# A change to a kernel

A Trainium2 kernel in raw Bass. Each change is traced through the code before it is run; then its result is given, and at the end why.

## The inputs

From the reference program:

~~~python
D_MODEL = 1024
BATCH = 1
SEQ = 512
DEPTH = 1
N_META = 16
GLA_H = 4
GLA_DK = D_MODEL // 2 // GLA_H
GLA_DV = D_MODEL // GLA_H
GLA_LR = 16
GLA_TAU = 16.0
GLA_CHUNK = 64
DSA_H = 16
DSA_DH = D_MODEL // DSA_H
DSA_Q_LORA = D_MODEL // 4
DSA_KV_LAT = D_MODEL // 8
IDX_H = 8
IDX_D = 64
TOPK_MAX = 256
QBLK = 128
ML_H = 4
ML_DK = D_MODEL // 2 // ML_H
ML_DV = D_MODEL // ML_H
ML_CONV = 4
ML_CHUNK = 64
T5_BUCKETS = 32
T5_MAX_DIST = 128
D_FF = 4 * D_MODEL
EPS = 1e-6
NEG = -1e30
COL_SPLITS = (
    GLA_H * GLA_DK, GLA_H * GLA_DK, GLA_H * GLA_DV, GLA_H * GLA_DV, GLA_LR,
    DSA_Q_LORA, DSA_KV_LAT, IDX_D, IDX_H,
    ML_H * ML_DK, ML_H * ML_DK, ML_H * ML_DV, ML_H * ML_DV, ML_H, ML_H,
    D_MODEL, D_MODEL, D_MODEL,
)
N_COLS = sum(COL_SPLITS)
kernel_name = "hybrid_gla_dsa_mlstm_trunk"
~~~

The reference program's inputs, by name, type and shape:

~~~text
x: float32 [1, 512, 1024]
meta_tokens: float32 [16, 1024]
t5_bias: float32 [32, 16]
g_pre_mix: float32 [1, 1024]
w_in: float32 [1, 1024, 9696]
b_in: float32 [1, 9696]
w_gla_a2: float32 [1, 16, 512]
b_gla_a: float32 [1, 512]
g_gla_head: float32 [1, 256]
w_br_gla: float32 [1, 1024, 1024]
g_dsa_q: float32 [1, 256]
w_dsa_uq: float32 [1, 256, 2048]
w_idx_q: float32 [1, 256, 512]
g_dsa_kv: float32 [1, 128]
w_dsa_uv: float32 [1, 16, 128, 64]
idx_ln_g: float32 [1, 64]
idx_ln_b: float32 [1, 64]
w_br_dsa: float32 [1, 1024, 1024]
ml_conv: float32 [1, 4, 1024]
ml_f_bias: float32 [1, 4]
g_ml_head: float32 [1, 256]
w_br_ml: float32 [1, 1024, 1024]
w_out: float32 [1, 1024, 1024]
g_post_mix: float32 [1, 1024]
g_pre_mlp: float32 [1, 1024]
w_up: float32 [1, 1024, 4096]
w_down: float32 [1, 4096, 1024]
g_post_mlp: float32 [1, 1024]
~~~

## The kernel

This version passes the check below. Parts that the changes do not touch are left out, as marked.

~~~python
import concourse.bass as bass
from concourse import mybir
from contextlib import ExitStack
FP32 = mybir.dt.float32
F32R = mybir.dt.float32r
BF16 = mybir.dt.bfloat16
U32 = mybir.dt.uint32
ACT = mybir.ActivationFunctionType
ALU = mybir.AluOpType
D = 1024
SEQ = 512
META = 16
# ... lines 13 to 15 left out
KT = D // P
QT = SEQ // P
HEADS = 4
DK = D // 2 // HEADS
DV = D // HEADS
DSA_H = 16
IDX_H = 8
TOPK = 128
FF = 4 * D
FT = FF // P
# ... lines 26 to 34 left out
BIAS_AT = [368, 256, 128, 0]
# ... lines 36 to 93 left out
        self.kind, self.m, self.kt, self.both, self.rhs, self.off, self.width = kind, m, kt, both, rhs, off, width
def plan():
    chunks, tiles = [], {}
    state = {"done": 0, "slot": 0, "freed": [0, 0]}
    def tile(name, use, new=0, kind="F", **k):
# ... lines 99 to 133 left out
    for m in range(2):
        feature(f"gb{m}", "w_in", C_GATE + D + m * P)
    c = chunk("w_idx_q", 0, 512, 2)
    for m in range(4):
        tile(f"iq{m}", [c], int(m == 3), kind="F", m=P, kt=2, both=False, rhs="cq", off=m * P, width=512)
# ... lines 139 to 143 left out
    def gate(name):
        m = int(name[2:])
        feature(name, "w_in", (C_MO if name[:2] == "mo" else C_GATE + D) + m * P)
# ... lines 147 to 187 left out
    for h in range(HEADS):
# ... lines 189 to 191 left out
        else:
            gates("tc", C_GATE + 2 * D, 0, 2)
        if h + 1 < HEADS:
            all_values(f"mv{h + 1}", C_MV + (h + 1) * DV)
    gates("tc", C_GATE + 2 * D, 2, 8)
    for m in range(8):
        feature(f"yc{m}", "w_br_ml", m * P, rhs="y")
    for hf in range(2):
# ... lines 200 to 207 left out
    for hf in range(2):
        for n in range(FT // 2):
            c = chunk("w_down", hf * 512, 512, 2, 2 * n)
            tile(f"down{hf}_{n}", [c], 1, kind="O")
            state["slot"] ^= 1
            state["freed"][tiles[f"down{hf}_{n}"].slot] -= 1
# ... lines 214 to 228 left out
def build(nc, a, line, scratch, rows, out):
    chunks, real, tl = plan()
    ctx = ExitStack()
    with ctx:
# ... lines 233 to 266 left out
        (table, L, PT, PTm, kvT, kvn, kvm, keep, low, psm, prec, q4, qlat, S, top8, rl, wi, stage) = region(YO, [
# ... lines 268 to 271 left out
            ("top8", [P, 8], FP32), ("rl", [P, 2, ALL], FP32), ("wi", [P, QT, IDX_H], FP32), ("stage", [P, SEQ], FP32)])
# ... lines 273 to 277 left out
        kn, hsel, qmask, wtail, qtail = region(LO, [
            ("kn", [P, ALL], FP32), ("hsel", [IDX_H, P], FP32), ("qmask", [P, META], FP32), ("wtail", [P, META], FP32),
            ("qtail", [P, IDX_H // 2 * META], FP32)])
# ... lines 281 to 286 left out
        X, Xm, grow, junk, brow, ss = region(QO, [
            ("X", [P, QT, D], FP32), ("Xm", [META, D], FP32), ("grow", [P, D], FP32), ("junk", [P, D], FP32),
# ... lines 289 to 292 left out
        (sgate, gtmp, vb, qh, kh, vh, vm, AT, ATm, sqo, rso, on, km) = region(AO, [
            ("sgate", [P, 2, SEQ], FP32), ("gtmp", [P, 2, SEQ], FP32), ("vb", [P, D], FP32),
# ... lines 295 to 297 left out
        BO = AO + (2 * SEQ * 2 + D + 2 * SEQ + 2 * ALL + 2 * QT * DV + 2 * DV + QT * SEQ + SEQ + 2 * SEQ + SEQ + 2 * SEQ + 2 * P) * 4
# ... lines 299 to 317 left out
        UO = NO + 2 * KT * SEQ * 4
        (U,) = region(UO, [("U", [P, FT, SEQ], FP32)])
        xn, dg = region(UO, [("xn", [P, QT, D], FP32), ("dg", [P, QT, P], FP32)])
        uh, ul, rrow = region(XO, [("uh", [P, 4, SEQ], F32R), ("ul", [P, 4, SEQ], F32R), ("rrow", [P, SEQ], FP32)])
        gains, jk, ssf, hres = region(UO + FT * SEQ * 4, [
            ("gains", [P, 2, D], FP32), ("jk", [P, SEQ], FP32), ("ssf", [P, 3, QT, 2], FP32),
            ("hres", [P, QT, D], FP32)])
        def gate_store(m):
            return [vh[:, 0, 0:2, :].rearrange("p a b -> p (a b)"), vh[:, 0, 2:4, :].rearrange("p a b -> p (a b)"),
                    kh[:, 0, 0:SEQ], qh[:, 0, :], vb[:, 0:SEQ], vb[:, SEQ:D], AT[:, 0, :], AT[:, 1, :]][m]
        def Ls(v):
            return L[:, v % 6, :] if v % 6 < 4 else rl[:, v % 6 - 4, :]
        GP = [ctx.enter_context(nc.psum_tensor(f"GP{i}", [P, 1024], FP32)) for i in range(2)]
        PA = [ctx.enter_context(nc.psum_tensor(f"PA{i}", [P, 1024], FP32)) for i in range(2)]
        def bank(i):
            return PA[i // 2][:, (i % 2) * SEQ:(i % 2 + 1) * SEQ]
        def halves(ps, n=P):
            return ps[0:n, :].rearrange("p (a b) -> p a b", a=2)[:, :, 0:HALF]
        def two(t, n=P):
            return t[0:n, 0:ALL].rearrange("p (a b) -> p a b", a=2)
        def accumulators(name, hf, t):
            pair = GP if hf else PA
            return pair[t // 2][:, (t % 2) * SEQ:(t % 2 + 1) * SEQ]
# ... lines 341 to 345 left out
        act_c, dve_c, pool_c = sem("act_chain"), sem("dve_chain"), sem("pool_chain")
# ... lines 347 to 376 left out
        ld_h, ld_g, tok_done, o_ss, h_ok, n_ok = sem("ld_h"), sem("ld_g"), sem("tok_done"), sem("o_ss"), sem("h_ok"), sem("n_ok")
        nt_ps, nh_ok, nl_ok = sem("nt_ps"), sem("nh_ok"), sem("nl_ok")
        h0_ss, g0_ok, dg_ok, rr_ps, rr_ok = sem("h0_ss"), sem("g0_ok"), sem("dg_ok"), sem("rr_ps"), sem("rr_ok")
        d0_ss, d0_ok = sem("d0_ss"), sem("d0_ok")
        U_ok, uh_ok, ul_ok, fin, out_done = sem("U_ok"), sem("uh_ok"), sem("ul_ok"), sem("fin"), sem("out_done")
# ... lines 382 to 384 left out
        SCORES = (QT - 1) * IDX_H
# ... lines 386 to 397 left out
        def _(sp):
# ... lines 399 to 401 left out
            for c in real:
# ... lines 403 to 417 left out
                if 6 <= c["r"] < 14:
                    sp.wait_ge(line_out, 16)
                    r_ = 16 * (c["r"] - 6)
                    sp.dma_start(scratch[r_:r_ + 16, :, 0:LINE], line.unsqueeze(0).broadcast_to([16, DSA_H, LINE])).then_inc(line_rep, 16)
# ... lines 422 to 443 left out
                if c["src"] == "w_down" and c["c0"] == 0 and c["k0"] == 0:
                    sp.wait_ge(h_ok, 2 * QT)
                    sp.dma_start(gains[:, 0, :], a["g_post_mlp"].broadcast_to([P, D])).then_inc(ld_g, 16)
            for t in range(QT):
                for hf in range(2):
                    sp.wait_ge(fin, 2 * t + hf + 1)
                    sp.dma_start(out[0, t * P:(t + 1) * P, hf * SEQ:(hf + 1) * SEQ],
                                 hres[:, t, hf * SEQ:(hf + 1) * SEQ]).then_inc(out_done, 16)
            sp.wait_ge(out_done, 16 * 2 * QT)
        @block.gpsimd
        def _(pool):
            nc.gpsimd.memset(grow[:, 0:3 * D // 4], 0.0).then_inc(grow_zero, 1)
# ... lines 456 to 479 left out
            nc.gpsimd.tensor_copy(sel[:, :].rearrange("p (h q) -> p h q", q=META),
                                  ident[0:META, 0:META].unsqueeze(1).broadcast_to([META, IDX_H, META])).then_inc(masks, 1)
            pool.wait_ge(masks, 3 + len(LEVELS))
            for c in real:
# ... lines 484 to 490 left out
                for at in range(0, n, PIECE):
                    to = min(at + PIECE, n)
                    part = nc.gpsimd.tensor_tensor(lo[:, at:to], src[:, at:to], hi[:, at:to].bitcast(FP32), ALU.subtract)
                part.then_inc(split_done, 1)
        @block.scalar
        def _(act):
            n = [0]
            def seq(ins):
                n[0] += 1
                ins.then_inc(act_c, 1)
                act.wait_ge(act_c, n[0])
            def lnexp():
                nc.scalar.preload_act_table_set("natural_log_exp_and_others")
            def inv_root(t, src, width, wait=False, add=True):
                seq(nc.scalar.activation(t, src, ACT.Ln, bias=eps[0:t.shape[0], :] if add else 0.0, scale=1.0 / width))
                return nc.scalar.activation(t, t, ACT.Exp, scale=-0.5)
# ... lines 507 to 518 left out
            def input_norm(t):
# ... lines 520 to 522 left out
                seq(nc.scalar.activation(junk[0:n_, :], src, ACT.Square, accum_out=ss[0:n_, t:t + 1]))
                inv_root(ss[0:n_, t:t + 1], ss[0:n_, t:t + 1], D, wait=True).then_inc(rs_ok, 1)
# ... lines 525 to 545 left out
            def gate_b(m):
                nc.scalar.activation(mix[:, m, :], ready(f"gb{m}")[:, 0:SEQ], ACT.Identity, bias=cc("gate", 8 + m)).then_inc(gfree[tl[f"gb{m}"].slot], 1)
            for k in range(2):
                nc.scalar.activation(cq[:, k, :], ready(f"cq{k}")[:, 0:SEQ], ACT.Identity, bias=cc("cq", k)).then_inc(gfree[tl[f"cq{k}"].slot], 1)
            whole("cq0")
            whole("cq1")
            nc.scalar.activation(sq[:, :, :], cq[:, :, :], ACT.Square).then_inc(cqsq, 1)
            nc.scalar.activation(two(ki), halves(ready("ik")), ACT.Identity, bias=cc("ik")).then_inc(gfree[tl["ik"].slot], 1)
            act.wait_ge(ssq_ps, 1)
            inv_root(rq[:, :], PA[0][:, 0:SEQ], 2 * P).then_inc(rq_ok, 1)
            nc.scalar.activation(two(small), halves(ready("small")), ACT.Identity, bias=cc("small")).then_inc(gfree[tl["small"].slot], 1)
            act.wait_ge(xc_ok, 1)
            nc.scalar.activation(sqk[:, :], xc[:, :], ACT.Square).then_inc(xcsq, 1)
            nc.scalar.activation(two(ckv), halves(ready("ckv")), ACT.Identity, bias=cc("ckv")).then_inc(gfree[tl["ckv"].slot], 1)
# ... lines 560 to 562 left out
            nc.scalar.activation(sqk[:, :], ckv[:, :], ACT.Square).then_inc(kvsq, 1)
# ... lines 564 to 572 left out
            nc.scalar.activation(wi[:, 0:QT - 1, :], PA[0][:, WIO:WIO + (QT - 1) * IDX_H].rearrange("p (t h) -> p t h", h=IDX_H),
                                 ACT.Copy, scale=IDX_H ** -0.5).then_inc(kvn_ok, 1)
            def hold_in(m):
                if m:
                    act.wait_ge(hold_out, 16 * m)
                nc.scalar.activation(stage[:, :], ready(f"mo{m}")[:, 0:SEQ], ACT.Identity, bias=cc("mo", m)).then_inc(gfree[tl[f"mo{m}"].slot], 1)
# ... lines 579 to 581 left out
            def query(h):
                nc.scalar.activation(qlat[:, h, :], ready(f"uq{h}")[:, 0:SEQ], ACT.Copy, scale=-float(P) ** -0.5).then_inc(gfree[tl[f"uq{h}"].slot], 1)
            for m in range(4):
                nc.scalar.activation(qi[:, m, :], ready(f"iq{m}")[:, 0:SEQ], ACT.Copy, scale=0.125).then_inc(gfree[tl[f"iq{m}"].slot], 1)
            for m in range(4):
                whole(f"iq{m}")
            nc.scalar.activation(qtail[:, :].rearrange("p (k q) -> p k q", q=META), qi[:, :, TILE_AT[QT]:SEQ], ACT.Copy).then_inc(qtail_ok, 1)
            for v in range(SCORES):
                r, w = TILE_ROWS[1 + v // IDX_H], TILE_KEYS[1 + v // IDX_H]
# ... lines 591 to 610 left out
            def exps(v):
# ... lines 612 to 614 left out
                nc.scalar.activation(Ls(v)[0:r, 0:w], Ls(v)[0:r, 0:w], ACT.Exp, bias=low[0:r, v:v + 1], scale=-1.0,
                                     accum_out=psm[0:r, v:v + 1]).then_inc(p_exp, 1)
            def normalised(g):
# ... lines 618 to 620 left out
                for v in (2 * g, 2 * g + 1):
                    nc.scalar.activation(Ls(v)[0:r, 0:w], Ls(v)[0:r, 0:w], ACT.Copy, scale=prec[0:r, v:v + 1]).then_inc(p_nrm_a, 1)
# ... lines 623 to 672 left out
            act.dma_start(vb[:, :], a["b_in"][0:1, C_GV:C_GV + D].broadcast_to([P, D])).then_inc(ld_a, 16)
            act.wait_ge(a2_zero, 1)
            act.dma_start(a2[32:32 + META, :], a["w_gla_a2"][0]).then_inc(ld_a, 16)
            def gate_of(h):
                ps = ready(f"gg{h}")
# ... lines 678 to 680 left out
                nc.scalar.activation(two(gch), halves(ps), ACT.Abs, bias=cc("a2", h)).then_inc(gg_a, 1)
                act.wait_ge(gg_a, h + 1)
                seq(nc.scalar.activation(gch[:, :], gch[:, :], ACT.Exp, scale=-1.0))
                nc.scalar.activation(gch[:, :], gch[:, :], ACT.Ln, bias=1.0).then_inc(gg_l, 1)
            def level(h, l):
                k = len(LEVELS) * h + l
                act.wait_ge(lv_w, k + 1)
                nc.scalar.activation(E[:, :], E[:, :], ACT.Exp, scale=1.0 / 16.0).then_inc(lv_e, 1)
            def off(h):
# ... lines 690 to 693 left out
                nc.scalar.activation(QQ[:, :], g0[:, META:ALL], ACT.Exp, scale=1.0 / 16.0).then_inc(od_e, 1)
                nc.scalar.activation(gf[:, :], g0[:, META - 1::P], ACT.Exp, scale=1.0 / 16.0).then_inc(od_e, 1)
                seq(nc.scalar.activation(gt[:, :], g0[:, META - 1::P], ACT.Copy, scale=1.0 / 16.0))
                nc.scalar.activation(KHt[:, 0:META], g0[:, 0:META], ACT.Exp, bias=gt[:, 0:1], scale=-1.0 / 16.0).then_inc(od_e, 1)
                for j in range(3):
                    nc.scalar.activation(KHt[:, META + j * P:META + (j + 1) * P], g0[:, META + j * P:META + (j + 1) * P],
                                         ACT.Exp, bias=gt[:, j + 1:j + 2], scale=-1.0 / 16.0).then_inc(od_e, 1)
# ... lines 701 to 709 left out
            def head_norm(k, src):
                nc.scalar.activation(sqo[:, :, :], src, ACT.Square).then_inc(av_sq, 1)
                act.wait_ge(av_ss, k + 1)
                inv_root(rso[:, :], bank(2), DV).then_inc(av_rs, 1)
            def raw(h, v):
                m = 2 * h + v
                ps = ready(f"gr{m}")
                if h:
                    act.wait_ge(silu_ok, 2 * h)
                nc.scalar.activation(gtmp[:, v, :], ps[:, 0:SEQ], ACT.Identity, bias=cc("gr", m)).then_inc(gfree[tl[f"gr{m}"].slot], 1)
# ... lines 720 to 726 left out
            def gate_in(name, at, m):
                ps = ready(f"{name}{m}")
                nc.scalar.activation(gate_store(m), ps[:, 0:SEQ], ACT.Identity, bias=cc("gate", at + m)).then_inc(gfree[tl[f"{name}{m}"].slot], 1)
# ... lines 730 to 781 left out
            act.dma_start(vb[:, :], a["b_in"][0:1, C_MV:C_MV + D].broadcast_to([P, D])).then_inc(ld_v, 16)
# ... lines 783 to 785 left out
            seq(nc.scalar.activation(lf, lf, ACT.Exp, scale=-1.0))
            nc.scalar.activation(lf, lf, ACT.Ln, bias=1.0).then_inc(fl_ok, 1)
            def conv_in(h, q):
                k = 2 * h + q
                ps = ready(f"m{'qk'[q]}{h}")
# ... lines 791 to 793 left out
                nc.scalar.activation(zc[:, 3:3 + ALL].rearrange("p (a b) -> p a b", a=2), halves(ps), ACT.Identity,
                                     bias=cc(f"m{'qk'[q]}", h)).then_inc(gfree[tl[f"m{'qk'[q]}{h}"].slot], 1)
# ... lines 796 to 807 left out
            def maxima(h):
# ... lines 809 to 816 left out
                nc.scalar.activation(Wt[:, :], Mt[:, :], ACT.Exp, bias=uTt[:, h:h + 1], scale=-1.0).then_inc(w_ok, 1)
            def floor_of(h):
                act.wait_ge(em_in, 16 * (h + 1))
                nc.scalar.activation(emn[:, :], emn[:, :], ACT.Exp).then_inc(em_ok, 1)
            def decay(h, j):
# ... lines 822 to 824 left out
                nc.scalar.activation(Wd[:, j % 2, 0:d], Md[:, at:at + d], ACT.Exp, bias=uT[:, j, h:h + 1], scale=-1.0).then_inc(w_ok, 1)
                if j < QT - 1:
                    nc.scalar.activation(Wd[:, j % 2, d:SEQ - at], Mb[:, at + d:SEQ], ACT.Exp, bias=uT[:, j, h:h + 1],
                                         scale=-1.0).then_inc(w_ok, 1)
# ... lines 829 to 843 left out
            def head_squares(h):
                act.wait_ge(av_ps, HEADS + h + 1)
                nc.scalar.activation(sqo[:, :, :], PA[0][:, :].rearrange("p (a b) -> p a b", a=2), ACT.Square).then_inc(av_sq, 1)
                act.wait_ge(dn_ok, h + 1)
                nc.scalar.activation(gtmp[:, 1, :], gtmp[:, 0, :], ACT.Square, scale=(2 * EPS) ** 0.5).then_inc(dn_sq, 1)
            def head_root(h):
                act.wait_ge(av_ss, HEADS + h + 1)
                inv_root(rso[:, :], bank(2), DV, add=False).then_inc(av_rs, 1)
# ... lines 852 to 892 left out
            act.dma_start(hres[:, :, :], a["x"][0].rearrange("(t p) d -> p t d", p=P)).then_inc(ld_h, 16)
            for n_, g_ in enumerate(["g_post_mix", "g_pre_mlp"]):
                act.dma_start(gains[:, n_, :], a[g_].broadcast_to([P, D])).then_inc(ld_g, 16)
# ... lines 896 to 898 left out
            def first_half(k, t, src):
                seq(nc.scalar.activation(jk[:, :], src, ACT.Square, accum_out=ssf[:, k, t, 0:1]))
                return nc.scalar.activation(ssf[:, k, t, 0:1], ssf[:, k, t, 0:1], ACT.Identity, bias=eps[:, :], scale=1.0 / D)
            def root(k, t, src):
                seq(nc.scalar.activation(jk[:, :], src, ACT.Square, accum_out=ssf[:, k, t, 1:2]))
                seq(nc.scalar.activation(ssf[:, k, t, 0:1], ssf[:, k, t, 1:2], ACT.Ln, bias=ssf[:, k, t, 0:1], scale=1.0 / D))
                return nc.scalar.activation(ssf[:, k, t, 0:1], ssf[:, k, t, 0:1], ACT.Exp, scale=-0.5)
            act.wait_ge(gemm_done, tl["out0_3"].val)
            for t in range(QT):
                first_half(0, t, accumulators("out", 0, t)).then_inc(h0_ss, 1)
            def projected(t):
                act.wait_ge(tok_done, t + 1)
                act.wait_ge(h0_ss, t + 1)
                root(0, t, accumulators("out", 1, t)).then_inc(o_ss, 1)
            def high_norm(t):
                for hf in range(2):
                    act.wait_ge(nt_ps, 2 * t + hf + 1)
                    nc.scalar.activation(nh[:, 4 * hf:4 * hf + 4, t * P:(t + 1) * P],
                                         accumulators("out", hf, t).rearrange("p (f n) -> p f n", n=P), ACT.Copy).then_inc(nh_ok, 1)
            def residual(t):
                act.wait_ge(h_ok, 2 * t + 1)
                seq(first_half(1, t, hres[:, t, 0:SEQ]))
                if t == QT - 1:
                    high_norm(t)
                act.wait_ge(h_ok, 2 * t + 2)
                seq(root(1, t, hres[:, t, SEQ:D]))
                nc.scalar.activation(dg[:, t, :], ident[:, :], ACT.Copy, scale=ssf[:, 1, t, 0:1]).then_inc(dg_ok, 1)
            projected(0)
            projected(1)
            residual(0)
            high_norm(0)
            projected(2)
# ... lines 931 to 938 stand in the diff
                if k >= 4:
                    act.wait_ge(gemm_done, tl[f"down{(k - 4) // FT}_{(k - 4) % FT // 2}"].val)
                nc.scalar.activation(uh[:, k % 4, :], U[:, k % FT, :], ACT.Copy).then_inc(uh_ok, 1)
            for m in range(FT):
                whole(f"up{m}")
                nc.scalar.activation(U[:, m, :], U[:, m, :], ACT.Square).then_inc(U_ok, 1)
                if m >= FT - 4:
                    hidden_high(m - FT + 4)
            for k in range(4, 2 * FT):
                hidden_high(k)
                if k == FT + 3:
                    for t in range(QT):
                        first_half(2, t, accumulators("down", 0, t)).then_inc(d0_ss, 1)
            for t in range(QT):
                act.wait_ge(tok_done, QT + t + 1)
                act.wait_ge(d0_ss, t + 1)
                root(2, t, accumulators("down", 1, t)).then_inc(o_ss, 1)
        @block.vector
        def _(dve):
            n = [0]
            def seq(ins):
                n[0] += 1
                ins.then_inc(dve_c, 1)
                dve.wait_ge(dve_c, n[0])
            def ready(name):
                t = tl[name]
                dve.wait_ge(gemm_done, t.val)
                return GP[t.slot]
            def whole(name):
                dve.wait_ge(gfree[tl[name].slot], tl[name].freed)
            def twice(out_, meta, signal):
                nc.vector.tensor_copy(out_.rearrange("p (a b) -> p a b", a=2),
                                      meta.unsqueeze(1).broadcast_to([meta.shape[0], 2, META])).then_inc(signal, 1)
            tt, ts, stt = nc.vector.tensor_tensor, nc.vector.tensor_scalar, nc.vector.scalar_tensor_tensor
            nc.vector.memset(brow[:, :], 0.0).then_inc(row_zero, 1)
            nc.vector.memset(ones[:, :], 1.0).then_inc(ones_ok, 1)
            nc.vector.memset(grow[:, 3 * D // 4:D], 0.0).then_inc(grow_zero, 1)
# ... lines 976 to 980 left out
            def input_scaled(t):
                dve.wait_ge(rs_ok, t + 1)
                dve.wait_ge(ld_x[t], 16)
                if t == QT:
                    stt(Xm[:, :], Xm[:, :], ss[0:META, QT:QT + 1], GP[1][0:META, :], ALU.mult, ALU.mult).then_inc(xn_ok, 1)
                elif t == 0:
                    for c in (slice(0, SEQ), slice(SEQ, D)):
                        dve.wait_ge(gain_ps, 1 + c.start // SEQ)
                        ins = stt(X[:, t, c], X[:, t, c], ss[:, t:t + 1], GP[1][:, c], ALU.mult, ALU.mult)
                    ins.then_inc(xn_ok, 1)
                else:
                    stt(X[:, t, :], X[:, t, :], ss[:, t:t + 1], GP[1][:, :], ALU.mult, ALU.mult).then_inc(xn_ok, 1)
            def input_low(t):
                if t == QT:
                    dve.wait_ge(xh_ok, KT + 1)
                    tt(xl[:, :, 0:META], PA[1][:, 0:KT * META].rearrange("p (k m) -> p k m", m=META),
# ... lines 997 to 1000 left out
                for hf in range(2):
                    dve.wait_ge(xh_ok, 2 * t + hf + 1)
                    c = slice(META + t * P, META + (t + 1) * P)
                    tt(xl[:, 4 * hf:4 * hf + 4, c], bank(2 * (t % 2) + hf).rearrange("p (f n) -> p f n", n=P),
# ... lines 1005 to 1019 left out
            for k in range(2):
                seq(stt(cq[:, k, :], cq[:, k, :], cc("dq", k), rq[:, :], ALU.mult, ALU.mult))
            seq(nc.vector.tensor_copy(cqh[:, :, :], cq[:, :, :]))
            tt(cql[:, :, :], cq[:, :, :], cqh[:, :, :].bitcast(FP32), ALU.subtract).then_inc(cqs_ok, 1)
            dve.wait_ge(ssq_ps, 2)
            whole("ik")
            stt(two(xc), halves(PA[0]), -1.0 / P, two(ki), ALU.mult, ALU.add).then_inc(xc_ok, 1)
            dve.wait_ge(rk_ok, 1)
            dve.wait_ge(xc_ok, 1)
            seq(stt(kn[:, :], xc[:, :], cc("ig"), rk[:, :], ALU.mult, ALU.mult))
            ts(kn[:, :], kn[:, :], cc("ib"), None, ALU.add).then_inc(kn_ok, 1)
            dve.wait_ge(rk_ok, 2)
            stt(kvT[:, :], ckv[:, :], cc("dkv"), rk[:, :], ALU.mult, ALU.mult).then_inc(kvT_ok, 1)
            dve.wait_ge(masks, 3 + len(LEVELS))
            nc.vector.tensor_copy(hsel[:, :].rearrange("h (two k q) -> h two k q", two=2, q=META),
                                  ident[0:IDX_H, 0:IDX_H].rearrange("h (k two) -> h two k", two=2).unsqueeze(3).broadcast_to([IDX_H, 2, IDX_H // 2, META])).then_inc(tail_sel, 1)
            nc.vector.tensor_reduce(out=qmask[:, :], in_=ident[:, :].rearrange("p (m q) -> p q m", q=META),
                                    axis=mybir.AxisListType.X, op=ALU.add).then_inc(tail_sel, 1)
            dve.wait_ge(kvn_ok, 3)
            dve.wait_ge(tail_sel, 2)
            stt(wtail[:, :], PA[0][:, WTO:WTO + META], IDX_H ** -0.5, qmask[:, :], ALU.mult, ALU.mult).then_inc(wtail_ok, 1)
            def topk(i, rounds):
# ... lines 1042 to 1044 left out
                for r in rounds:
                    if r == 0:
                        seq(tt(S[0:n_, i - 1, own], S[0:n_, i - 1, own], later_neg[0:n_, META:META + n_], ALU.add))
                    if r < TOPK // 8:
                        seq(nc.vector.max(top8[0:n_, :], sc))
                        seq(nc.vector.match_replace(sc, top8[0:n_, :], sc, MARK))
                    if r == TOPK // 8:
                        seq(ts(keep[0:n_, i - 1, 0:w], sc, MARK / 2, BIG, ALU.is_gt, ALU.mult))
                        tt(keep[0:n_, i - 1, own], keep[0:n_, i - 1, own], later_big[0:n_, META:META + n_], ALU.max).then_inc(keep_ok, 1)
            order = [(t, r) for t in range(1, QT + 1) for r in range(ROUNDS)]
            beside, rest = order[:SCORES - IDX_H], order[SCORES - IDX_H:]
            for v in range(SCORES):
                i, h = 1 + v // IDX_H, v % IDX_H
# ... lines 1058 to 1061 left out
                else:
                    dve.wait_ge(sc_acc, v)
                    stt(S[0:n_, i - 1, 0:w], rl[0:n_, v % 2, 0:w], wi[0:n_, i - 1, h:h + 1], S[0:n_, i - 1, 0:w],
                        ALU.mult, ALU.add).then_inc(sc_acc, 1)
                if v >= IDX_H:
                    tile_, r = beside[v - IDX_H]
                    dve.wait_ge(sc_acc, tile_ * IDX_H)
# ... lines 1069 to 1076 left out
            def logits(v):
# ... lines 1078 to 1081 left out
                if i < QT:
                    r, w = TILE_ROWS[i], TILE_KEYS[i]
                    lg, bias = bank(v % 2)[0:r, 0:w], table[0:r, h, BIAS_AT[i]:BIAS_AT[i] + w]
                else:
                    dve.wait_ge(tail_in, 16 * DSA_H)
                    r, w = P, ALL
                    lg, bias = PA[0][:, 0:w], table4[:, h, :]
                nc.vector.tensor_tensor_reduce(out=Ls(v)[0:r, 0:w], in0=lg, in1=bias, scale=1.0, scalar=3e38, op0=ALU.add,
                                               op1=ALU.min, accum_out=low[0:r, v:v + 1]).then_inc(lg_mn, 1)
# ... lines 1091 to 1094 left out
            def normalised(g):
# ... lines 1096 to 1098 left out
                seq(nc.vector.reciprocal(prec[0:r, 2 * g:2 * g + 2], psm[0:r, 2 * g:2 * g + 2]))
# ... lines 1100 to 1121 left out
            for m in range(KT):
                dve.wait_ge(yh_b, m + 1)
                tt(yl[:, m, :], bank(m % 4), yh[:, m, :].bitcast(FP32), ALU.subtract).then_inc(yl_b, 1)
            nc.vector.memset(a2[:, :], 0.0).then_inc(a2_zero, 1)
            for m in range(KT):
                dve.wait_ge(gb_sig, m + 1)
                tt(mix[:, m, :], mix[:, m, :], ready(f"yb{m}")[:, 0:SEQ], ALU.mult).then_inc(gfree[tl[f"yb{m}"].slot], 1)
# ... lines 1129 to 1135 left out
            def values(name, h, part):
                if part < 2:
                    t = tl[f"{name}{h}{'AB'[part]}"]
                    ps = ready(f"{name}{h}{'AB'[part]}")
                    tt(vh[:, h % 2, 2 * part:2 * part + 2, :], ps[:, 0:2 * DV].rearrange("p (t n) -> p t n", t=2),
                       vb[:, h * DV:(h + 1) * DV].unsqueeze(1).broadcast_to([P, 2, DV]), ALU.add).then_inc(gfree[t.slot], 1)
                    return
                ps = ready(f"{name}{h}M")
                dve.wait_ge(f16_ok, 2)
                stt(vm[0:2 * META, h % 2, :], vb[0:2 * META, h * DV:(h + 1) * DV], first16[:, :], ps[0:2 * META, 0:DV], ALU.mult, ALU.add).then_inc(gfree[tl[f"{name}{h}M"].slot], 1)
            def q_in(h):
                ts(qh[:, h % 2, :], ready(f"gq{h}")[:, 0:SEQ], cc("gq", h), DK ** -0.5, ALU.add, ALU.mult).then_inc(gfree[tl[f"gq{h}"].slot], 1)
            def k_in(h):
                ts(two(kh[:, h % 2, :]), halves(ready(f"gk{h}")), cc("gk", h), None, ALU.add).then_inc(gfree[tl[f"gk{h}"].slot], 1)
            def forget(h):
                ps = ready(f"gg{h}")
                g0 = G[:, h % 2, :]
                dve.wait_ge(gg_l, h + 1)
                ts(two(g0), halves(ps), cc("a2", h), 0.0, ALU.add, ALU.min).then_inc(gfree[tl[f"gg{h}"].slot], 1)
            def forget_sums(h):
                g0 = G[:, h % 2, :]
                whole(f"gg{h}")
                seq(tt(gch[:, :], g0, gch[:, :], ALU.subtract))
                nc.vector.tensor_tensor_scan(g0[:, 0:META], ones[:, 0:META], gch[:, 0:META], 0.0, ALU.mult, ALU.add)
                for i in range(QT):
                    s0 = slice(META + i * P, META + (i + 1) * P)
                    ins = nc.vector.tensor_tensor_scan(g0[:, s0], ones[:, :], gch[:, s0], 0.0, ALU.mult, ALU.add)
# ... lines 1163 to 1166 left out
            def lv_write(h, l):
# ... lines 1168 to 1175 left out
                tt(E[:, 0:SEQ // 2].rearrange("p (n b) -> p n b", b=B), up, mid, ALU.subtract)
                tt(E[:, SEQ // 2:SEQ].rearrange("p (n b) -> p n b", b=B), mid, lo_, ALU.subtract).then_inc(lv_w, 1)
            def lv_mul(h, l):
# ... lines 1179 to 1186 left out
                tt(QL[:, k % 2, :].rearrange("p (n b) -> p n b", b=B), uq, E[:, 0:SEQ // 2].rearrange("p (n b) -> p n b", b=B), ALU.mult)
                if k:
                    dve.wait_ge(lv_qk, k)
                tt(lo_, lk, E[:, SEQ // 2:SEQ].rearrange("p (n b) -> p n b", b=B), ALU.mult).then_inc(lv_qk, 1)
# ... lines 1191 to 1207 left out
            def off(h):
                dve.wait_ge(od_e, 6 * h + 6)
                seq(tt(KHt[:, :], KHt[:, :], kh[:, h % 2, 0:ALL - P], ALU.mult))
                twice(km[:, h % 2, 0:2 * META], KHt[:, 0:META], km_ok)
                tt(QQ[:, :], QQ[:, :], qh[:, h % 2, :], ALU.mult).then_inc(od_q, 1)
# ... lines 1213 to 1220 left out
            def sum_squares(k):
                dve.wait_ge(av_sq, k + 1)
                tt(sqo[:, 0, :], sqo[:, 0, :], sqo[:, 1, :], ALU.add).then_inc(sum_sq, 1)
            def scaled(k, gname, src):
                dve.wait_ge(av_rs, k + 1)
                for v in range(2):
                    stt(on[:, v, :], src(v), cc(gname, v), rso[:, :], ALU.mult, ALU.mult).then_inc(on_ok, 1)
            def silus(h):
                for v in range(2):
                    m = 2 * h + v
                    dve.wait_ge(sg_ok, m + 1)
                    tt(sgate[:, v, :], gtmp[:, v, :], sgate[:, v, :], ALU.mult).then_inc(silu_ok, 1)
            def branch_out(base, h):
                dve.wait_ge(on_ok, base + 2 * h + 2)
                for v in range(2):
# ... lines 1236 to 1239 left out
                    tt(on[:, v, :], on[:, v, :], sgate[:, v, :], ALU.mult).then_inc(y_ok, 1)
            def low_parts(base, h):
                for v in range(2):
                    m = 2 * h + v
                    dve.wait_ge(ms_ok, base + m + 1)
                    tt(yl[:, m, :], on[:, v, :], yh[:, m, :].bitcast(FP32), ALU.subtract).then_inc(yl_b, 1)
# ... lines 1246 to 1298 left out
            def mixing(branch, name):
                for m in range(KT):
# ... lines 1301 to 1304 left out
                    tt(gtmp[:, m % 2, :], ready(f"{name}{m}")[:, 0:SEQ], gate_store(m), ALU.mult).then_inc(gfree[tl[f"{name}{m}"].slot], 1)
                    whole(f"{name}{m}")
                    tt(mix[:, m, :], mix[:, m, :], gtmp[:, m % 2, :], ALU.add).then_inc(mix_ok, 1)
                    if branch:
                        dve.wait_ge(ms_ok, 16 + m + 1)
                        tt(mixl[:, m, :], mix[:, m, :], mixh[:, m, :].bitcast(FP32), ALU.subtract).then_inc(yl_b, 1)
# ... lines 1311 to 1322 left out
            seq(ts(bcum, bcum, col[GR, ROWS["fb"]:ROWS["fb"] + 1], None, ALU.add))
            nc.vector.memset(fbias, 0.0).then_inc(ms_d, 1)
            dve.wait_ge(fl_ok, 1)
            seq(ts(bcum, bcum, 0.0, None, ALU.min))
            seq(tt(lf, bcum, lf, ALU.subtract))
            dve.wait_ge(M_one, 1)
            seq(nc.vector.tensor_tensor_scan(bcum, M, lf, 0.0, ALU.mult, ALU.add))
            seq(tt(u, u, bcum, ALU.subtract))
            twice(um, u[:, SEQ:ALL], u_ok)
            seq(nc.vector.tensor_tensor_scan(M, u, u, 0.0, ALU.max, ALU.max))
            stt(bcum, bcum, -1.0, M, ALU.mult, ALU.subtract).then_inc(M_ok, 1)
# ... lines 1334 to 1341 left out
            stt(later_t[:, :], later_bigT[0:2 * META, 0:META], first16[:, :], later_bigT[0:2 * META, META:2 * META], ALU.mult, ALU.add).then_inc(ml_c, 1)
            dve.wait_ge(ml_c, 3)
            dve.wait_ge(ld_v, 16)
            def conv(h, q):
# ... lines 1346 to 1351 left out
                seq(ts(cv[:, :], zc[:, 0:ALL], w(0), None, ALU.mult))
                for tap in range(1, 4):
                    ins = stt(cv[:, :], zc[:, tap:tap + ALL], w(tap), cv[:, :], ALU.mult, ALU.add)
                    if tap < 3:
                        seq(ins)
                ins.then_inc(cv_ok, 1)
            def conv_mul(h, q):
# ... lines 1359 to 1361 left out
                if q == 0:
                    stt(qh[:, h % 2, :], cv[:, META:ALL], DK ** -0.5, sgc[:, META:ALL], ALU.mult, ALU.mult).then_inc(qk_ok, 1)
                else:
                    tt(kh[:, h % 2, :], cv[:, :], sgc[:, :], ALU.mult).then_inc(qk_ok, 1)
                    dve.wait_ge(qk_ok, 2 * h + 2)
                    twice(km[:, h % 2, 0:2 * META], kh[:, h % 2, SEQ:ALL], km_ok)
            def masked(h):
                dve.wait_ge(mb_ok, 16 * (h + 1))
                tt(Md[:, :], Mb[:, :], later[:, :], ALU.add)
                tt(Mt[:, :], Mb[0:2 * META, SEQ - META:SEQ], later_t[:, :], ALU.add).then_inc(md_ok, 1)
            def weights_of(h, j):
# ... lines 1373 to 1377 left out
                tt(AT[:, j, 0:w], b[:, 0:w], Wd[:, j % 2, 0:w], ALU.mult).then_inc(at_ok, 1)
                if j == QT - 1:
                    tt(ATt[0:2 * META, :], b[0:2 * META, SEQ - META:SEQ], Wt[:, :], ALU.mult).then_inc(at_ok, 1)
            def denominator(h):
                dve.wait_ge(av_ps, HEADS + h + 1)
                dve.wait_ge(em_ok, h + 1)
                seq(tt(gtmp[:, 0, :], bank(3), emn[:, :], ALU.max))
                stt(gtmp[:, 0, :], bank(3), -1.0, gtmp[:, 0, :], ALU.mult, ALU.max).then_inc(dn_ok, 1)
            def head_sums(h):
                dve.wait_ge(av_sq, HEADS + h + 1)
                seq(tt(sqo[:, 0, :], sqo[:, 0, :], sqo[:, 1, :], ALU.add))
                dve.wait_ge(dn_sq, h + 1)
                stt(sqo[:, 0, :], gtmp[:, 1, :], BIG, sqo[:, 0, :], ALU.min, ALU.add).then_inc(sum_sq, 1)
# ... lines 1391 to 1424 left out
                        values("mv", h + 1, part)
            head_scaled(HEADS - 1)
            branch_out(8, HEADS - 1)
            low_parts(8, HEADS - 1)
            mixing(1, "yc")
            dve.wait_ge(ld_h, 16)
            dve.wait_ge(ld_g, 32)
            def add_to_residual(name, t, k, signal):
                for hf in range(2):
                    c = slice(hf * SEQ, (hf + 1) * SEQ)
                    seq(stt(xn[:, t, c], accumulators(name, hf, t), ssf[:, k, t, 0:1], gains[:, 0, c], ALU.mult, ALU.mult))
                    tt(hres[:, t, c], hres[:, t, c], xn[:, t, c], ALU.add).then_inc(signal, 1)
# ... lines 1437 to 1446 stand in the diff
                    else:
                        seq(stt(ps, ps, ssf[:, 0, t, 0:1], gains[:, 0, c], ALU.mult, ALU.mult))
                        tt(hres[:, t, c], ps, hres[:, t, c], ALU.add).then_inc(h_ok, 1)
                    dve.wait_ge(h_ok, 2 * t + hf + 1)
                    tt(xn[:, t, c], hres[:, t, c], gains[:, 1, c], ALU.mult).then_inc(n_ok, 1)
            def low_norm(t):
                for hf in range(2):
                    dve.wait_ge(nh_ok, 2 * t + hf + 1)
                    c = slice(t * P, (t + 1) * P)
                    tt(nl[:, 4 * hf:4 * hf + 4, c], accumulators("out", hf, t).rearrange("p (f n) -> p f n", n=P),
                       nh[:, 4 * hf:4 * hf + 4, c].bitcast(FP32), ALU.subtract).then_inc(nl_ok, 1)
            for t in range(QT):
                first_gained(t)
            residual_scaled(0)
            residual_scaled(1)
# ... lines 1462 to 1469 stand in the diff
            dve.wait_ge(rr_ok, 1)
            def hidden_low(k):
                dve.wait_ge(U_ok, k % FT + 1)
                dve.wait_ge(uh_ok, k + 1)
                tt(ul[:, k % 4, :], U[:, k % FT, :], uh[:, k % 4, :].bitcast(FP32), ALU.subtract).then_inc(ul_ok, 1)
            for m in range(FT):
                ps = ready(f"up{m}")
                stt(U[:, m, :], ps[:, 0:SEQ], 0.0, rrow[:, :], ALU.max, ALU.mult).then_inc(gfree[tl[f"up{m}"].slot], 1)
                if m >= FT - 4:
                    hidden_low(m - FT + 4)
            for k in range(4, 2 * FT):
                hidden_low(k)
                if k == FT + 8:
                    dve.wait_ge(ld_g, 48)
                    for t in range(QT):
                        dve.wait_ge(d0_ss, t + 1)
                        ps = accumulators("down", 0, t)
# ... lines 1487 to 1497 stand in the diff
            def rhs(kind, k):
                if kind == "x":
                    return xh[:, k, META:ALL], xl[:, k, META:ALL]
                h_, l_ = {"cq": (cqh, cql), "y": (yh, yl), "n": (nh, nl)}[kind]
                return h_[:, k, :], l_[:, k, :]
            def gemm(name, part=None):
                t = tl[name]
                ks = range(t.kt) if part is None else range(*part) if isinstance(part, tuple) else range(part * t.kt // 2, (part + 1) * t.kt // 2)
                if part != 1 and ks[0] == 0:
                    if t.need:
                        pe.wait_ge(gfree[t.slot], t.need)
                    for c in t.chunks:
                        pe.wait_ge(split_done, chunks[c]["r"] + 1)
                ps = GP[t.slot]
                if t.kind == "F":
                    s0 = chunks[t.chunks[0]]["hl"]
                    for k in ks:
                        w = slice(k * t.width + t.off, k * t.width + t.off + t.m)
                        ah, al = rhs(t.rhs, k)
                        for p_, (wt, av, hx) in enumerate([(whi, ah, xh), (whi, al, xl), (wlo, ah, xh)]):
                            st, sp_ = (k == 0 and p_ == 0), (k == t.kt - 1 and p_ == 2)
                            if t.both:
                                for b in range(2):
                                    ins = mm(ps[0:t.m, b * SEQ:b * SEQ + HALF], wt[:, s0, w],
                                             hx[:, k, b * HALF:(b + 1) * HALF], start=st, stop=sp_)
                            else:
                                ins = mm(ps[0:t.m, 0:SEQ], wt[:, s0, w], av, start=st, stop=sp_)
                elif t.kind in ("V", "VM", "VT"):
                    s0 = chunks[t.chunks[0]]["hl"]
                    if t.kind != "V":
                        for k in range(KT):
                            w = slice(k * P, (k + 1) * P)
                            mm(ps[0:2 * META, 0:DV], xm[:, k, :], whi[:, s0:s0 + 2, w], start=(k == 0), stop=False)
                            ins = mm(ps[0:2 * META, 0:DV], xm[:, k, :], wlo[:, s0:s0 + 2, w], start=False, stop=(k == KT - 1))
                    tokens = [] if t.kind != "V" else [0, 1] if part is None else [part]
                    first = 0 if name[0] == "m" else META
                    for i in tokens:
                        tok = slice(first + (t.off + i) * P, first + (t.off + i + 1) * P)
                        o_ = ps[:, i * DV:(i + 1) * DV]
# ... lines 1537 to 1540 left out
                else:
                    h = int(name[2:])
                    for b in range(2):
                        ins = mm(ps[:, b * SEQ:b * SEQ + HALF], a2[:, h * DK:(h + 1) * DK], small[:, b * HALF:(b + 1) * HALF],
# ... lines 1545 to 1547 left out
            def token_gemm(name, n, hf, parts, tiles=range(QT), last=False):
# ... lines 1549 to 1551 left out
                for k in range(2):
                    ah, al = parts(k)
                    for i in tiles:
                        for p_, (av, wt) in enumerate([(ah, whi), (ah, wlo), (al, whi)]):
                            ins = mm(accumulators(name, hf, i), av[:, i * P:(i + 1) * P], wt[:, c["hl"], k * SEQ:(k + 1) * SEQ],
# ... lines 1557 to 1576 left out
            for c in (slice(0, SEQ), slice(SEQ, D)):
# ... lines 1578 to 1610 left out
            def summed(ps, src):
                for b in range(2):
                    ins = mm(ps[:, b * SEQ:b * SEQ + HALF], ones[:, :], src[:, b * HALF:(b + 1) * HALF], start=True, stop=True)
                ins.then_inc(ssq_ps, 1)
            def evacuated(*names):
                for nm in names:
                    pe.wait_ge(gfree[tl[nm].slot], tl[nm].freed)
# ... lines 1618 to 1637 left out
            evacuated("ik")
# ... lines 1639 to 1651 left out
            evacuated("small")
            for t in range(QT):
                nc.tensor.transpose(PA[0][:, t * P:(t + 1) * P], kvT[:, t * P:(t + 1) * P], ident[:, :])
                if t < QT - 1:
                    nc.tensor.transpose(PA[0][:, WIO + t * IDX_H:WIO + (t + 1) * IDX_H],
                                        small[0:IDX_H, (t + 1) * P:(t + 2) * P], ident[0:IDX_H, 0:IDX_H])
            pe.wait_ge(tail_sel, 1)
            mm(PA[0][:, WTO:WTO + META], hsel[:, :], small[0:IDX_H, SEQ:ALL], start=True, stop=True)
            nc.tensor.transpose(PA[0][0:META, QT * P:(QT + 1) * P], kvT[:, QT * P:ALL], ident[:, :]).then_inc(kvn_ps, 1)
            pe.wait_ge(cqs_ok, 1)
            for m in range(4):
                gemm(f"iq{m}")
            pe.wait_ge(kn_ok, 1)
# ... lines 1665 to 1675 stand in the diff
                mm(PA[v % 2][0:n_, 0:w], qi[r, h // 2, TILE_AT[i]:TILE_AT[i] + n_],
                   kn[r, 0:w], start=True, stop=True).then_inc(sc_ps, 1)
                for name in SCORE_FILL.get(v, []):
                    gemm(name)
            pe.wait_ge(sc_rl, SCORES - 1)
            pe.wait_ge(qtail_ok, 1)
            for c in (slice(0, SEQ), slice(SEQ, ALL)):
                for s_ in range(2):
                    r = slice(64 * s_, 64 * s_ + 64)
                    ins = mm(PA[0][r, c], qtail[r, :], kn[r, c], start=True, stop=True)
            ins.then_inc(tw_ps, 1)
            for name in TAIL_FILL:
# ... lines 1688 to 1713 left out
            evacuated("uq0")
            logits(0)
            gemm("uq3")
            evacuated("uq1")
            logits(1)
            gemm(GROUP_FILL[0], (0, 2))
            evacuated(*[f"uq{h}" for h in range(2, DSA_H)])
# ... lines 1721 to 1816 left out
            for h in range(HEADS):
# ... lines 1818 to 1822 left out
                evacuated(f"gq{h}", f"gk{h}")
# ... lines 1824 to 1854 left out
                evacuated(f"gv{h}A", f"gv{h}B", f"gv{h}M")
# ... lines 1856 to 1890 left out
            for h in range(HEADS):
# ... lines 1892 to 1913 left out
                evacuated(f"mv{h}A", f"mv{h}B", f"mv{h}M")
# ... lines 1915 to 1918 left out
                nxt("mvB")
                nxt("mvM")
            squares(2 * HEADS - 1)
            for m in range(5, KT):
                gemm(f"tc{m}")
            pe.wait_ge(yl_b, 3 * KT)
            for m in range(KT):
                gemm(f"yc{m}")
            def mixed(n_):
                return lambda k: (mixh[:, 2 * n_ + k, :], mixl[:, 2 * n_ + k, :])
            pe.wait_ge(on_ok, 4 * HEADS)
            for n_ in range(4):
# ... lines 1931 to 1938 stand in the diff
                                                  xn[:, t, (4 * hf + f) * P:(4 * hf + f + 1) * P], ident[:, :])
                        if t == QT - 2 and hf == 0 and f == 0:
                            ins.then_inc(gemm_done, 1)
                    ins.then_inc(nt_ps, 1)
            def half(name, hf):
                t = tl[name]
                s0 = chunks[t.chunks[0]]["hl"]
                pe.wait_ge(gfree[t.slot], t.need)
# ... lines 1947 to 1952 stand in the diff
                return ins
            for t in range(QT):
                for n_ in range(4):
                    ins = token_gemm("out", n_, 1, mixed(n_), tiles=[t])
                    if t == QT - 1 and n_ < 3:
                        ins.then_inc(gemm_done, 1)
                    if t >= 2 and n_ == 1:
                        transposed(t - 2)
                ins.then_inc(tok_done, 1)
            pe.wait_ge(tok_done, QT)
# ... lines 1963 to 1972 stand in the diff
                ins = mm(accumulators("out", 0, 0)[:, t * P:(t + 1) * P], ones[:, :], dg[:, t, :], start=True, stop=True)
            ins.then_inc(rr_ps, 1)
            half("up1", 1).then_inc(gemm_done, 1)
            for m in range(2, FT):
                gemm(f"up{m}")
            def hidden(n_):
                return lambda k: (uh[:, (2 * n_ + k) % 4, :], ul[:, (2 * n_ + k) % 4, :])
            for n_ in range(FT // 2):
                pe.wait_ge(ul_ok, 2 * n_ + 2)
                token_gemm("down", n_, 0, hidden(n_), last=True)
            evacuated(f"up{FT - 1}", f"up{FT - 2}")
            for n_ in range(FT // 2 - 2):
                pe.wait_ge(ul_ok, FT + 2 * n_ + 2)
                token_gemm("down", n_, 1, hidden(n_), last=True)
            for t, n_ in [(0, 0), (1, 0), (0, 1), (1, 1), (2, 0), (2, 1), (3, 0), (3, 1)]:
                pe.wait_ge(ul_ok, 2 * FT - 2 + 2 * n_)
                ins = token_gemm("down", FT // 2 - 2 + n_, 1, hidden(FT // 2 - 2 + n_), tiles=[t])
                if n_:
                    ins.then_inc(tok_done, 1)
# ... lines 1992 to 2003 left out
def kernel(**inputs):
# ... lines 2005 to 2019 left out
    out = nc.dram_tensor("out_h", (1, SEQ, D), FP32, kind="ExternalOutput").ap()
# ... lines 2021 to 2023 left out
~~~

## The check

Each version is built for the chip and then run in the instruction-level simulator with its race detector on. The run must end, and the outputs must be finite and agree with the reference within bounds. A version can fail by a data race, a semaphore race, a deadlock, NaN or inf, wrong values, a read of memory that it has not written, or a refusal by the build. The simulator fills memory that was never written with NaN and refuses most reads of bytes that still belong to an earlier tile.

## Change 1, to the kernel above

~~~diff
--- before.py
+++ after.py
@@ -931,8 +931,8 @@
             residual(1)
             high_norm(1)
             projected(3)
+            high_norm(2)
             residual(2)
-            high_norm(2)
             residual(3)
             def hidden_high(k):
                 act.wait_ge(U_ok, k % FT + 1)
@@ -1437,10 +1437,10 @@
             def first_gained(t):
                 dve.wait_ge(h0_ss, t + 1)
                 tt(accumulators("out", 0, t), accumulators("out", 0, t), gains[:, 0, 0:SEQ], ALU.mult).then_inc(g0_ok, 1)
-            def residual_scaled(t):
+            def residual_scaled(t, which=range(2)):
                 dve.wait_ge(o_ss, t + 1)
                 dve.wait_ge(g0_ok, t + 1)
-                for hf in range(2):
+                for hf in which:
                     c, ps = slice(hf * SEQ, (hf + 1) * SEQ), accumulators("out", hf, t)
                     if hf == 0:
                         stt(hres[:, t, c], ps, ssf[:, 0, t, 0:1], hres[:, t, c], ALU.mult, ALU.add).then_inc(h_ok, 1)
@@ -1462,8 +1462,9 @@
             low_norm(0)
             residual_scaled(2)
             low_norm(1)
-            residual_scaled(3)
+            residual_scaled(3, [0])
             low_norm(2)
+            residual_scaled(3, [1])
             low_norm(3)
             dve.wait_ge(rr_ps, 1)
             nc.vector.tensor_copy(rrow[:, :], accumulators("out", 0, 0)).then_inc(rr_ok, 1)
@@ -1487,11 +1488,12 @@
                         tt(ps, ps, gains[:, 0, 0:SEQ], ALU.mult).then_inc(d0_ok, 1)
             dve.wait_ge(d0_ok, QT)
             for t in range(QT):
+                dve.wait_ge(tok_done, QT + t + 1)
+                r_ = ssf[:, 2, t, 0:1]
+                seq(tt(xn[:, t, 0:SEQ], accumulators("down", 1, t), gains[:, 0, SEQ:D], ALU.mult))
                 dve.wait_ge(o_ss, QT + t + 1)
-                ps, r_ = accumulators("down", 1, t), ssf[:, 2, t, 0:1]
                 stt(hres[:, t, 0:SEQ], accumulators("down", 0, t), r_, hres[:, t, 0:SEQ], ALU.mult, ALU.add).then_inc(fin, 1)
-                seq(stt(ps, ps, r_, gains[:, 0, SEQ:D], ALU.mult, ALU.mult))
-                tt(hres[:, t, SEQ:D], ps, hres[:, t, SEQ:D], ALU.add).then_inc(fin, 1)
+                stt(hres[:, t, SEQ:D], xn[:, t, 0:SEQ], r_, hres[:, t, SEQ:D], ALU.mult, ALU.add).then_inc(fin, 1)
         @block.tensor
         def _(pe):
             mm = nc.tensor.matmul
@@ -1665,11 +1667,11 @@
             pe.wait_ge(kvn_ok, 3)
             pe.wait_ge(wtail_ok, 1)
             pe.wait_ge(rk_ok, 2)
-            for m in range(4):
-                evacuated(f"iq{m}")
             for v in range(SCORES):
                 i, h = 1 + v // IDX_H, v % IDX_H
                 n_, w = TILE_ROWS[i], TILE_KEYS[i]
+                if v < IDX_H and v % 2 == 0:
+                    evacuated(f"iq{v // 2}")
                 if v >= 2:
                     pe.wait_ge(sc_rl, v - 1)
                 r = slice(64 * (h % 2), 64 * (h % 2) + 64)
@@ -1931,8 +1933,8 @@
                 pe.wait_ge(yl_b, 3 * KT + 2 * n_ + 2)
                 token_gemm("out", n_, 0, mixed(n_), last=True)
             evacuated("yc6", "yc7")
-            def transposed(t):
-                for hf in range(2):
+            def transposed(t, which=range(2)):
+                for hf in which:
                     pe.wait_ge(n_ok, 2 * t + hf + 1)
                     for f in range(4):
                         ins = nc.tensor.transpose(accumulators("out", hf, t)[:, f * P:(f + 1) * P],
@@ -1947,6 +1949,8 @@
                 pe.wait_ge(split_done, chunks[t.chunks[0]]["r"] + 1)
                 tok = slice(hf * 2 * P, (hf + 1) * 2 * P)
                 for k in range(KT):
+                    if hf and k == KT // 2:
+                        pe.wait_ge(nl_ok, 8)
                     for p_, (wt, xx) in enumerate([(whi, nh), (whi, nl), (wlo, nh)]):
                         ins = mm(GP[t.slot][:, tok], wt[:, s0, k * P:(k + 1) * P], xx[:, k, tok],
                                  start=(hf == 0 and k == 0 and p_ == 0), stop=(hf == 1 and k == KT - 1 and p_ == 2))
@@ -1963,10 +1967,11 @@
             transposed(2)
             pe.wait_ge(nl_ok, 4)
             half("up0", 0)
-            transposed(3)
+            transposed(3, [0])
             pe.wait_ge(nl_ok, 6)
             half("up1", 0)
-            pe.wait_ge(nl_ok, 8)
+            transposed(3, [1])
+            pe.wait_ge(nl_ok, 7)
             half("up0", 1).then_inc(gemm_done, 1)
             pe.wait_ge(dg_ok, QT)
             for t in range(QT):
~~~

### Trace

1. Hunks in order.
 - ACT: `high_norm(2)` moves ahead of `residual(2)` (nt_ps, nh_ok, nh).
 - DVE: `residual_scaled` gains `which`; tile 3's two halves are split around `low_norm(2)` (h_ok, n_ok, PA[1], GP[1]).
 - DVE tail: the first multiply now writes `xn[:, t, 0:SEQ]` from `accumulators("down", 1, t)` after a `tok_done` wait, ahead of the `o_ss` wait; the in-place PSUM product is gone.
 - PE scores: the four `evacuated("iq…")` waits move into the loop at v = 0, 2, 4, 6.
 - PE: `transposed` gains `which`; `half` waits `nl_ok` 8 at k = 4 for hf = 1; `transposed(3)` is split around `half("up1", 0)`; the wait before `half("up0", 1)` falls from 8 to 7.

2. Does some score matmul run before its query rows exist? Its operand is `qi[r, h // 2, …]`. At v = 0 and 1, h // 2 = 0, and iq0 was waited at v = 0. At v = 2 the wait is iq1; at v = 6 it is iq3. For v = 8 and above all four waits lie behind. The waits `kvn_ok` 3, `wtail_ok` 1 and `rk_ok` 2, which release PA, stay in front of the loop. Fill gemms wait on their own `t.need`. The score loop is sound on the printed lines; SCORE_FILL itself is left out.

3. Bank map: `pair = GP if hf else PA`, so out half 0 of tile t lives in PA[t//2], bank t%2, and half 1 in GP[t//2], bank t%2. `half` writes `GP[t.slot][:, tok]`, tok 0:256 or 256:512, the first bank of its slot. The existing waits (`nl_ok` 4 before up0, 6 before up1) fit up0 in GP[0] and up1 in GP[1]. The slot assignment is partly left out.

4. Can the three queues lock up around tile 3? ACT runs projected(3), high_norm(2), residual(2), residual(3).
 - high_norm(2) needs `nt_ps` 6, from `transposed(2)`, which needs `n_ok` 6 from residual_scaled(2); that needs `o_ss` 3, given before projected(3).
 - DVE then runs residual_scaled(3, [0]) on `o_ss` 4, giving h_ok 7 and n_ok 7; low_norm(2) on nh_ok 5 and 6, giving nl_ok 6; residual_scaled(3, [1]), giving n_ok 8.
 - PE takes nl_ok 4, up0 half 0, n_ok 7, nl_ok 6, up1 half 0, n_ok 8.
 - ACT's residual(3) passes h_ok 7, then high_norm(3) takes nt_ps 7 and 8, then h_ok 8.
 - low_norm(3) follows, and PE passes nl_ok 7 and later 8.

 Each wait has a producer that comes earlier in this chain, so no cycle forms.

5. Is `nl_ok` 7 enough for `half("up0", 1)`? It reads token columns 256:512, tiles 2 and 3. For k = 0..3 it needs the hf = 0 low parts of both tiles: tile 2 is complete at 6, tile 3 half 0 at 7. For k = 4..7 it needs tile 3 half 1, and `if hf and k == KT // 2` with KT = 8 waits for 8 at k = 4. `transposed(3, [1])`, on which 8 depends, was issued earlier. nh is covered because low_norm waits `nh_ok` first.

6. Does the moved `transposed(3, [1])` spoil up1's partial sum? It writes GP[1] bank 1; up1 accumulates in GP[1] bank 0. The Trainium skill's PSUM page says a starting matmul clears bits only in the 2 KiB bank holding its output, so the sum survives. While PE works on bank 0, DVE's residual_scaled(3, [1]) reads and writes bank 1, which is another bank and so no collision. `transposed(3, [0])` goes into PA[1] bank 1 after n_ok 7, which follows DVE's last use of it.

7. Does `residual_scaled` called twice break its counts? DVE alone increments h_ok, and tile 3 yields 7 then 8, matching `2 * t + hf + 1`. On ACT, the early high_norm(2) writes nh and touches neither jk nor ssf, so its neighbours do not clash.

8. Tail, SBUF side: xn overlays U from UO. `xn[:, t, 0:SEQ]` covers the bytes of U[:, 2t, :], so U[0], U[2], U[4] and U[6]. Their last readers are k = 32, 34, 36 and 38. DVE's own `hidden_low(63)` waits `uh_ok` 64, after every ACT `hidden_high`. ACT's reads are finished, and DVE's own lie behind its `d0_ok` wait. `seq` completes the xn write before the later stt reads it. `gains[:, 0, SEQ:D]` is behind `ld_g` 48. `fin` rises 2t+1, 2t+2 as SP expects. Each DVE op has at most one PSUM input.

9. Tail, PSUM side. DVE now has:
 `dve.wait_ge(tok_done, QT + t + 1)` then `seq(tt(xn[:, t, 0:SEQ], accumulators("down", 1, t), …))`.
 ACT has `act.wait_ge(tok_done, QT + t + 1)`, `act.wait_ge(d0_ss, t + 1)`, then `root(2, t, accumulators("down", 1, t))`, whose first instruction is `Square` over that same 512-column source. For t = 0 both await tok_done 5, and both then read GP[0] bank 0 across all 128 partitions. Does anything order them? `o_ss` QT+t+1 is given after ACT's read, but DVE now waits for it after its tt. `d0_ok` and `d0_ss` concern PA and finished long before. No wait stands between the two reads. In the old text the `o_ss` wait came first and separated them.

10. Are two reads harmless? As data they carry no hazard, since neither writes. The Trainium skill's PSUM page, however, counts ScalarE read against VectorE read on one bank and quadrant as a collision that raises an error and returns wrong data. Both start on the same semaphore value and stream 512 columns, so overlap is expected at t = 0; t = 3 repeats it in GP[1] bank 1 with tok_done 8. The surrounding kernel keeps such reads apart even where no data requires it: `forget` waits `gg_l` although it does not read gch, and the wtail stt waits `kvn_ok` 3 although it uses no kvn result.

11. Weighing: the score hunk, the split of tile 3 and the nl_ok staging close. The one open place is the unordered ACT and DVE reading of `accumulators("down", 1, t)`, met first at t = 0 and expected on ordinary schedules. The forecast is a PSUM bank conflict between the Square and the new tt. The remaining doubt is whether the detector counts two reads of a bank; if it does not, the values should come out right.

Verdict before the run: it fails with a data race (chance of passing: 33 in 100).

### Result

The version failed with a data race.

~~~text
PsumBankConflict: PSUM bank conflict (core 0): Activation READ(GP0) and the earlier DVE READ(GP0) both use PSUM bank 0, partitions 0-31, and nothing orders them: the earlier instruction is DVE instruction #1011 and engine Activation is only synchronized with DVE instructions through #1010.
Prior Instruction I-5806 : DVE TensorTensor wait:S[tok_done]>=5 out=[dt.float32@xn_set:[[4096, 128], [1, 512]]] in=[dt.float32@GP0_set:[[1024, 128], [1, 512]], dt.float32@gains_set+512:[[2048, 128], [1, 512]]] op=AluOpType.mult  update:S[dve_chain]++1
Current Instruction I-3575 : ACT Activation wait:S[d0_ss]>=1 out=[dt.float32@jk_set:[[512, 128], [1, 512]], dt.float32@ssf_set+17:[[24, 128], [1, 1]]] in=[dt.float32@GP0_set:[[1024, 128], [1, 512]], 0, 1, 0] func=ActivationFunctionType.Square  update:S[act_chain]++1
~~~

## Trying a fix

Steps 9 and 10 found it. DVE #1011 is the new `tt` of tile 0 on `GP0` bank 0; I-3575 is `root`'s `Square`. ACT is synchronized only through #1010. DVE must follow `Square` alone: waiting for `o_ss` first would undo the early multiply. `d0_ss` can carry that signal.

~~~diff
--- before.py
+++ after.py
@@ -901,5 +901,10 @@
                 return nc.scalar.activation(ssf[:, k, t, 0:1], ssf[:, k, t, 0:1], ACT.Identity, bias=eps[:, :], scale=1.0 / D)
             def root(k, t, src):
-                seq(nc.scalar.activation(jk[:, :], src, ACT.Square, accum_out=ssf[:, k, t, 1:2]))
+                squared = nc.scalar.activation(jk[:, :], src, ACT.Square, accum_out=ssf[:, k, t, 1:2])
+                if k == 2:
+                    squared.then_inc(d0_ss, 1)
+                    act.wait_ge(d0_ss, QT + t + 1)
+                else:
+                    seq(squared)
                 seq(nc.scalar.activation(ssf[:, k, t, 0:1], ssf[:, k, t, 1:2], ACT.Ln, bias=ssf[:, k, t, 0:1], scale=1.0 / D))
                 return nc.scalar.activation(ssf[:, k, t, 0:1], ssf[:, k, t, 0:1], ACT.Exp, scale=-0.5)
@@ -1490,4 +1495,5 @@
             for t in range(QT):
                 dve.wait_ge(tok_done, QT + t + 1)
+                dve.wait_ge(d0_ss, QT + t + 1)
                 r_ = ssf[:, 2, t, 0:1]
                 seq(tt(xn[:, t, 0:SEQ], accumulators("down", 1, t), gains[:, 0, SEQ:D], ALU.mult))
~~~

`d0_ss` reaches 4 from the `Identity` of the half-0 `first_half` calls, then 5 to 8 from the four final squares. DVE starts its multiply after the matching `Square`, while `Ln` and `Exp` may still run. ACT's own wait replaces the `act_c` step, so `ssf` stays ordered. Reusing the count risks a semaphore race, but the new increments follow `tok_done` 5, which lies behind DVE's earlier `d0_ss` waits through `ul_ok`. A hidden later conflict is the remaining doubt. Chance of passing: 88 in 100.

The patched version passed the check.

The run confirms that DVE's multiply and ACT's `Square` no longer meet in a bank in the simulator; the version was not run on a chip. The patch cures the fault and gives up only their overlap; the multiply still precedes the `o_ss` wait. "DVE must follow `Square` alone" is too strong: ACT could wait for the multiply instead. The tile 3 split, score hunk and `nl_ok` staging passed together, none proven alone.

## Why change 1 failed

The deciding rule is in the Trainium skill's PSUM page: two engines may not use one bank and quadrant at once, reads included. In the kernel before the change, `dve.wait_ge(o_ss, QT + t + 1)` came before DVE's first read of `accumulators("down", 1, t)`. That page reports an error and wrong data for overlapping ScalarE and VectorE reads, so on a chip the kernel could be expected to go wrong when they overlap (not run).

The trace in hindsight. Steps 9 and 10 decided it, with the right pair, bank and semaphore value. In step 10, "even where no data requires it" is false for its second example: the `wtail` stt reads a matmul result in PA[0], and among its printed waits only `kvn_ok` 3 can order that write before the read, through ACT lines that are left out. It is false for the `forget` example too: the `ts` in `forget` releases the PSUM slot through `gfree`, and on the printed lines the `gg_l` wait is what puts ACT's `Abs` read of that slot before the release. `forget_sums` also reads `gch` with no `gg_l` wait of its own, so the same wait puts ACT's Ln before that read.

The message settles the doubt in step 11: two reads of one bank do count. The patched version keeps the score hunk, the tile 3 split and the `nl_ok` staging, which agrees with steps 2 to 7 in the simulator only. Steps 2 and 3 rested partly on left-out SCORE_FILL and slot lines, as they said.

To carry over. When a wait is moved past a PSUM read to start an engine earlier, check whether that wait was also what kept the read apart from another engine's access to the same bank and quadrant, even if neither access writes.
